# A change to a kernel

A Trainium2 kernel in Tile. Each change is traced through the code before it is run; then its result is given, and at the end why.

## The inputs

From the reference program:

~~~python
D_MODEL = 1024
BATCH = 1
SEQ = 2048
DEPTH = 2
DEC_BATCH = 8
DEC_SEQ = 4
PAST_LEN = 16384
PAGE_SIZE = 128
N_MIXERS = 2
N_ATTN_LAYERS = (DEPTH + 1) // 2
N_LRU_LAYERS = DEPTH // 2
N_HEADS = 8
N_KV_HEADS = 2
HEAD_DIM = D_MODEL // N_HEADS
ATTN_WIDTH = N_HEADS * HEAD_DIM
KV_WIDTH = N_KV_HEADS * HEAD_DIM
N_IDX_HEADS = 16
IDX_DIM = 64
TOPK_MAX = 256
ROPE_THETA = 500000.0
ROT_FRAC = 4
Q_BLOCK = 128
ATTN_SPLITS = (ATTN_WIDTH, KV_WIDTH, KV_WIDTH, N_IDX_HEADS * IDX_DIM, IDX_DIM, N_IDX_HEADS, ATTN_WIDTH)
IN_A = sum(ATTN_SPLITS)
LRU_WIDTH = D_MODEL
N_LRU_BLOCKS = 4
LRU_BLOCK = LRU_WIDTH // N_LRU_BLOCKS
CONV_W = 4
LRU_C = 8.0
EPS = 1e-6
POOL_SLACK = 1.25
kernel_name = "hybrid_dsa_rglru_adaln_step"
F32 = jnp.float32
~~~

The reference program's inputs, by name, type and shape:

~~~text
x_prompt: float32 [1, 2048, 1024]
x_sample: float32 [8, 4, 1024]
cache_k: float32 [1, 1280, 128, 2, 128]
cache_v: float32 [1, 1280, 128, 2, 128]
cache_idx_k: float32 [1, 1280, 128, 64]
state_conv: float32 [1, 8, 3, 1024]
state_h: float32 [1, 8, 1024]
page_table: int32 [8, 128]
c_prompt: float32 [1, 1024]
c_sample: float32 [8, 1024]
norm_g: float32 [2, 1024]
ada_w: float32 [2, 1024, 3072]
ada_b: float32 [2, 3072]
attn_w_in: float32 [1, 1024, 3664]
attn_q_norm: float32 [1, 128]
attn_k_norm: float32 [1, 128]
attn_w_out: float32 [1, 1024, 1024]
lru_w_in: float32 [1, 1024, 2048]
lru_conv_w: float32 [1, 4, 1024]
lru_conv_b: float32 [1, 1024]
lru_w_a: float32 [1, 4, 256, 256]
lru_b_a: float32 [1, 1024]
lru_w_x: float32 [1, 4, 256, 256]
lru_b_x: float32 [1, 1024]
lru_lam: float32 [1, 1024]
lru_w_out: float32 [1, 1024, 1024]
~~~

## The kernel

This version passes the check below. Parts that the changes do not touch are left out, as marked.

~~~python
import math
from contextlib import ExitStack
import numpy as np
import concourse.bass as bass
import concourse.tile as tile
from concourse import mybir
from concourse._compat import with_exitstack
F32 = mybir.dt.float32
F32R = mybir.dt.float32r
BF16 = mybir.dt.bfloat16
I32 = mybir.dt.int32
U32 = mybir.dt.uint32
# ... lines 13 to 15 left out
PSUM = bass.MemoryType.PSUM
DRAM = bass.MemoryType.DRAM
P = 128
D = 1024
S = 2048
NT = S // P
KT = D // P
H = 8
HD = 128
IH = 16
ID = 64
NB = 8
TD = 4
RS = NB * TD
# ... lines 30 to 33 left out
NEG = -1.0e30
# ... lines 35 to 47 left out
def _inv_cdf(p):
    lo, hi = -12.0, 12.0
    for _ in range(200):
# ... lines 51 to 56 left out
def _constants():
    c = {}
    r = np.arange(P)
    c["ident"] = np.eye(P, dtype=np.float32)
    c["causal"] = np.where(r[None, :] <= r[:, None], 0.0, NEG).astype(np.float32)
    z = np.zeros((P, NT), np.float32)
    cf = np.zeros((P, NT), np.float32)
    for t in range(2 * P, S):
# ... lines 65 to 74 left out
    c["s_nm"] = np.where((r[:, None] < 4) & (j4[None, :] < r[:, None]), NEG, 0.0).astype(np.float32)
# ... lines 76 to 82 left out
    for row in range(RS):
# ... lines 84 to 89 left out
    for order in (
        ["ident", "causal", "tk_z", "tk_c", "tk_h", "iota9"],
        ["s_lt", "s_nm", "s_rt", "s_slot", "iota256", "sel0", "s_e9", "one9"],
    ):
        at, cols = {}, 0
# ... lines 95 to 100 left out
_ROPE_P = np.ascontiguousarray(
    _rope_table(np.arange(S)).reshape(NT, P, 64).transpose(1, 0, 2).reshape(P, NT * 64)
)
_ROPE_S = np.ascontiguousarray(np.tile(_rope_table(PAST + np.arange(TD)), (NB, 1)))
# ... lines 105 to 111 left out
def rope(k, eng, z, nh, d, tab, tmp_pool, rows=P):
# ... lines 113 to 115 left out
    t1 = tmp_pool.tile([P, nh, r], F32, tag=f"rp1_{nh * r}", name="rp1")[:rows]
    t2 = tmp_pool.tile([P, nh, r], F32, tag=f"rp2_{nh * r}", name="rp2")[:rows]
# ... lines 118 to 135 left out
def rstd(k, pool, ss, n, rows, cols, tag):
    ms = pool.tile([P, cols], F32, tag=f"ms_{tag}", name="ms")[:rows]
    rs = pool.tile([P, cols], F32, tag=f"rs_{tag}", name="rs")[:rows]
    k.nc.vector.tensor_scalar(ms, ss, 1.0 / n, EPS, ALU.mult, ALU.add)
    k.nc.gpsimd.tensor_tensor(rs, ms, k.mhalf[:rows, :cols], ALU.pow)
# ... lines 141 to 146 left out
def setup(k, ctx, tc):
# ... lines 148 to 159 left out
    nc.vector.tensor_copy(k.ident_r, k.ident)
# ... lines 161 to 169 left out
def cond_t(k, pool, pps):
# ... lines 171 to 174 left out
    nc.scalar.activation(c, c, AF.Silu, bias=0.0, scale=1.0)
    ps = pps.tile([P, 512], F32, tag="z", name="cps")
    for j in range(KT):
        nc.tensor.transpose(ps[:, j * 16 : j * 16 + 9], c[:, j * P : (j + 1) * P], k.ident[:9, :9])
# ... lines 179 to 182 left out
def ada(k, li, pool, wpool, pps):
# ... lines 184 to 186 left out
    for part, name in ((1, "s"), (0, "b"), (2, "gate")):
        for half in range(2):
# ... lines 189 to 196 left out
            rows = pool.tile([41, 512], F32, tag="mrow", name="mrow")
            nc.vector.tensor_tensor(rows, ps[:41, :], ab, ALU.add)
            if name == "s":
                g = pool.tile([41, 512], F32, tag="grow", name="grow")
                nc.scalar.dma_start(g, dram_ap(k.a["norm_g"], li * D + n0, [[0, 41], [1, 512]]))
                nc.vector.scalar_tensor_tensor(rows, rows, k.one9[:41], g, ALU.add, ALU.mult)
            sl = slice(n0, n0 + 512)
            pb = pps.tile([P, 512], F32, tag="z", name="bps")
            nc.tensor.matmul(pb[:RS], k.s_e9[:41, :], rows, start=True, stop=True)
# ... lines 206 to 209 left out
            nc.tensor.matmul(pb[:1], k.sel0[:41, 0:1], rows, start=True, stop=True)
# ... lines 211 to 213 left out
def make_h(k, x, s, b, pool, pps, tpool, eng):
# ... lines 215 to 217 left out
    nc.scalar.activation(h, x, AF.Square, bias=0.0, scale=1.0, accum_out=ss)
# ... lines 219 to 223 left out
    for c in range(2):
        ps = pps.tile([P, 4, P], F32, tag="tr", name="htr")
        for j in range(4):
            nc.tensor.transpose(ps[:, j, :], h[:, (4 * c + j) * P : (4 * c + j + 1) * P], k.ident)
        split_ps(k, hi[:, 4 * c : 4 * c + 4, :], lo[:, 4 * c : 4 * c + 4, :], ps)
    return hi, lo
def load_w(k, src, row_stride, c0, w, wpool, engs, base=0):
    nc = k.nc
    out = []
    for kk in range(0, KT, 2):
# ... lines 234 to 239 left out
        out.append((hi, lo))
# ... lines 241 to 244 left out
    mm(ps, ah, bh, start=start, stop=False)
    mm(ps, ah, bl, start=False, stop=False)
    mm(ps, al, bh, start=False, stop=stop)
def evac_in(k, gi, i, ps, pool, eng):
# ... lines 249 to 251 left out
    rows = slice(i * P, (i + 1) * P)
    if gi == 0:
# ... lines 254 to 257 left out
        nc.scalar.activation(aw, w, AF.Abs, bias=0.0, scale=1.0 / 32.0)
        sg = k.sg_all[:, i, :]
        nc.vector.tensor_scalar(sg, w, 0.0, 2.0, ALU.is_ge, ALU.mult)
        nc.vector.tensor_scalar(sg, sg, -1.0, None, ALU.add)
        rope(k, eng, z, 1, ID, tab, pool)
        nc.sync.dma_start(k.o["ik_prompt"][rows, :], z[:, 0, :])
        off, n = G0 - a, b - G0
    elif gi in (1, 2):
# ... lines 266 to 272 left out
    elif gi in (3, 4, 5):
# ... lines 274 to 276 left out
        if gi == 3:
            nc.scalar.dma_start(k.o["v_prompt"][rows, :], z[:, 2:4, :].rearrange("p h d -> p (h d)"))
        sq = pool.tile([P, nh, HD], F32, tag="sq", name="sq", bufs=1)
        nc.scalar.activation(sq, z[:, :nh, :], AF.Square, bias=0.0, scale=1.0)
# ... lines 281 to 287 left out
        if gi == 3:
            nc.sync.dma_start(k.o["k_prompt"][rows, :], z[:, :nh, :].rearrange("p h d -> p (h d)"))
# ... lines 290 to 295 left out
    nc.scalar.activation(g[:, :n], ps[:, off : off + n], AF.Silu, bias=0.0, scale=1.0)
    c0 = a + off - G0
    nc.scalar.dma_start(k.g_d[i][:, c0 : c0 + n], g[:, :n])
def sample_h(k, li, x, pool, pps, tag):
    nc = k.nc
    ss = pool.tile([P, 2], F32, tag="sh_ss", name="sh_ss")
    for half in range(2):
        junk = pool.tile([P, 512], F32, tag="u", name="junk")
        nc.scalar.activation(junk[:RS], x[half], AF.Square, bias=0.0, scale=1.0, accum_out=ss[:RS, half : half + 1])
# ... lines 305 to 314 left out
    ps = pps.tile([P, KT, RS], F32, tag="tr", name="shps")
    for j in range(KT):
        nc.tensor.transpose(ps[:, j, :], x[j // 4][:, j % 4 * P : (j % 4 + 1) * P], k.ident[:RS, :RS])
# ... lines 318 to 325 left out
    ps = pst[:RS, :]
# ... lines 327 to 331 left out
def sample_evac(k, gi, ps, pool):
# ... lines 333 to 341 left out
    elif gi in (1, 2):
# ... lines 343 to 346 left out
    elif gi in (3, 4, 5):
# ... lines 348 to 353 left out
        nc.scalar.activation(sq, z[:, :nh, :], AF.Square, bias=0.0, scale=1.0)
# ... lines 355 to 371 left out
    nc.scalar.activation(g[:, :n], ps[:, off : off + n], AF.Silu, bias=0.0, scale=1.0)
    c0 = a + off - G0
    nc.sync.dma_start(k.sg_d[:, c0 : c0 + n], g[:, :n])
def sample_scores(k, pool, pps):
    nc = k.nc
    V = nc.vector
# ... lines 378 to 381 left out
    ps = pps.tile([P, 512], F32, tag="st", name="ptps")
    nc.tensor.transpose(ps[:, 0:8], ptf, k.ident[:8, :8])
    V.tensor_copy(k.pages, ps[:, 0:8])
    idx = pool.tile([P, 8, NB], I32, tag="s_idx", name="s_idx", bufs=1)
# ... lines 386 to 391 left out
    for o in range(2):
        for m in range(8):
            c0 = (2 * m + o) * ID
            nc.tensor.transpose(qps[:, o, m, :], qf[:, c0 : c0 + 2 * ID], k.ident[:RS, :RS])
    bd = pool.tile([P, NB, 2, TD, IH], F32, tag="bd", name="bd", bufs=1)
    V.memset(bd, 0.0)
    for par in range(2):
        pr = slice(par * 64, par * 64 + 64)
# ... lines 400 to 408 left out
    V.tensor_tensor(
        wm, k.s_w.unsqueeze(1).to_broadcast([RS, RS, IH]), k.ident[:RS, :RS].unsqueeze(2).to_broadcast([RS, RS, IH]), ALU.mult
    )
    ps = pps.tile([P, 512], F32, tag="st", name="s_wps")
    nc.tensor.matmul(ps, k.ones128[:RS], wm.rearrange("p r h -> p (r h)"), start=True, stop=True)
    wb = pool.tile([P, NB, TD * IH], F32, tag="s_wb", name="s_wb", bufs=1)
    V.tensor_copy(wb.rearrange("p b c -> p (b c)"), ps)
    ps = pps.tile([P, 512], F32, tag="st", name="s_kps")
    nc.tensor.transpose(ps[:ID, 0:RS], k.s_ki[:, 0, :], k.ident[:RS, :RS])
    kn = pool.tile([ID, RS], F32, tag="s_kn", name="s_kn", bufs=1)
    V.tensor_copy(kn, ps[:ID, 0:RS])
    ps = pps.tile([P, 512], F32, tag="sd", name="s_nps")
    for b in range(NB):
# ... lines 422 to 429 left out
    V.tensor_tensor(sn3, sn3, k.s_nm[:TD].unsqueeze(1).to_broadcast([TD, NB, TD]), ALU.add)
    rows = bass.AP(tensor=k.a["cache_idx_k"].tensor, offset=0, ap=[[1024, 1280 * 8], [1, 1024]])
    for b in range(NB):
        for e in range(8):
            raw = pool.tile([P, 1024], F32, tag="s_raw", name="s_raw")
            nc.gpsimd.indirect_dma_start(
                out=raw, out_offset=None, in_=rows, in_offset=bass.IndirectOffsetOnAxis(ap=idx[:, e, b : b + 1], axis=0)
            )
            for g in range(2):
                tp = pps.tile([P, 4, P], F32, tag="st", name="s_tp")
                for j in range(4):
                    nc.tensor.transpose(tp[:, j, :], raw[:, (g * 4 + j) * P : (g * 4 + j + 1) * P], k.ident)
# ... lines 442 to 455 left out
def sample_threshold(k, pool, pps):
    nc = k.nc
    V = nc.vector
    u, cand, m, f, keep = (pool.tile([P, RS], I32, tag=f"st_{x}", name=f"st_{x}", bufs=1) for x in "ucmfk")
    cnt = pool.tile([P, RS], F32, tag="st_cnt", name="st_cnt", bufs=1)
    cn = pool.tile([TD, RS], F32, tag="st_cn", name="st_cn", bufs=1)
    junk = pool.tile([P, P], BF16, tag="st_junk", name="st_junk", bufs=1)
# ... lines 463 to 470 left out
    def total(op, ps):
        V.tensor_tensor(cn, k.SN, fT[:TD], op)
        V.tensor_tensor(cnt[:TD], cnt[:TD], cn, ALU.add)
        nc.tensor.matmul(ps[:, 0:RS], k.ones128, cnt, start=True, stop=True)
        return ps[:, 0:RS]
    def count(op, ps):
        for r in range(RS):
            V.tensor_scalar(junk, k.SC[:, r, :], fT[:, r : r + 1], None, op, ALU.add, accum_out=cnt[:, r : r + 1])
        return total(op, ps)
    def count_top(op, ps):
        V.tensor_tensor(ge, C, fT.unsqueeze(2).to_broadcast([P, RS, 16]), op)
        V.tensor_reduce(cnt, ge, AX.X, ALU.add)
        return total(op, ps)
    def bisect(counter, ps):
        V.memset(u, 0)
        for bit in range(31, -1, -1):
            V.tensor_scalar(cand, u, top if bit == 31 else 1 << bit, None, ALU.bitwise_or)
            to_float(cand)
            V.tensor_scalar(keep, counter(ALU.is_ge, ps), TOPK - 0.5, None, ALU.is_ge)
# ... lines 490 to 494 left out
    ps = pps.tile([P, 512], F32, tag="sd", name="st_ps")
# ... lines 496 to 498 left out
    for hf in range(2):
        V.tensor_tensor(full[:, hf, :], C[:, :, hf * 8 + 7], fT, ALU.is_ge)
# ... lines 501 to 511 left out
    V.tensor_scalar(k.s_need, count(ALU.is_gt, ps4), -1.0, float(TOPK), ALU.mult, ALU.add)
def sample_select(k, pool, pps):
    nc = k.nc
    V = nc.vector
    def t32(name, n=1, dt=F32):
        return pool.tile([P, RS * n], dt, tag=f"ss_{name}", name=f"ss_{name}", bufs=1)
    thr, need = k.sT, k.s_need
    mnew = pool.tile([TD, RS, TD], F32, tag="ss_mnew", name="ss_mnew", bufs=1)
    V.tensor_tensor(
        mnew, k.SN.unsqueeze(2).to_broadcast([TD, RS, TD]), k.ident[:TD, :TD].unsqueeze(1).to_broadcast([TD, RS, TD]), ALU.mult
    )
    new = t32("new", 4)
    ps = pps.tile([P, 512], F32, tag="st", name="ss_nps")
# ... lines 525 to 528 left out
    fl = pool.tile([P, NB], I32, tag="ss_fl", name="ss_fl", bufs=1)
    pc, ph = (pool.tile([P, NB], F32, tag=f"ss_p{x}", name=f"ss_p{x}", bufs=1) for x in "ch")
# ... lines 531 to 536 left out
    for j, x in ((P, ph), (P + 1, pc)):
        V.tensor_copy(R[:, :, j].rearrange("p (b t) -> p b t", t=TD), x.unsqueeze(2).to_broadcast([P, NB, TD]))
# ... lines 539 to 542 left out
    for q in range(4):
        rr = slice(q * HR, (q + 1) * HR)
# ... lines 545 to 547 left out
        V.tensor_tensor(gt, x, bc, ALU.is_gt)
# ... lines 549 to 559 left out
        V.tensor_tensor(rank, rank, need[:, rr].unsqueeze(2).to_broadcast([P, HR, P]), ALU.is_le)
# ... lines 561 to 572 left out
    V.tensor_tensor(ngt3, new3, thr.unsqueeze(2).to_broadcast([P, RS, TD]), ALU.is_gt)
    V.tensor_tensor(neq3, new3, thr.unsqueeze(2).to_broadcast([P, RS, TD]), ALU.is_equal)
    V.tensor_tensor(run, need, teq, ALU.subtract)
    ok = t32("ok")
    for j in range(TD):
        V.scalar_tensor_tensor(ok, run, 0.5, neq3[:, :, j], ALU.is_ge, ALU.mult)
# ... lines 579 to 585 left out
    V.tensor_tensor(ms[:, :RS].rearrange("p (b t) -> p b t", t=TD), npast.rearrange("p (b t) -> p b t", t=TD), rt.to_broadcast([P, NB, TD]), ALU.mult)
    V.tensor_reduce(k.s_np, ms[:, :RS].rearrange("p (b t) -> p b t", t=TD), AX.X, ALU.add)
    V.tensor_scalar(ngt, ngt, -1.0, -NEG, ALU.add, ALU.mult)
    for j in range(TD):
        m4 = ms[:, :RS].rearrange("p (b t) -> p b t", t=TD)
        V.tensor_tensor(m4, ngt3[:, :, j].rearrange("p (b t) -> p b t", t=TD), rt.to_broadcast([P, NB, TD]), ALU.mult)
# ... lines 592 to 594 left out
    for r in range(RS):
        ge = pool.tile([P, 256], F32, tag="ss_ge", name="ss_ge")
        oh = pool.tile([P, 256], BF16, tag="ss_oh", name="ss_oh")
        V.tensor_scalar(ge, k.iota256, base[:, r : r + 1], None, ALU.is_ge)
        V.scalar_tensor_tensor(oh, k.iota256, cum[:, r : r + 1], ge, ALU.is_lt, ALU.mult)
        ps = pps.tile([P, 2, 256], F32, tag="sd", name="ss_ohps")
        for hf in range(2):
            nc.tensor.matmul(ps[:, hf, 0:130], oh[:, hf * P : (hf + 1) * P], R[:, r, :], start=True, stop=True)
        junk = pool.tile([P, P], BF16, tag="ss_junk", name="ss_junk", bufs=1)
        for hf in range(2):
            V.tensor_scalar(junk, ps[:, hf, 0:P], k.s_slot[:, hf : hf + 1], None, ALU.is_le, ALU.add, accum_out=tok[:, hf, r : r + 1])
# ... lines 606 to 610 left out
def sample_attend(k, pool, pps):
    nc = k.nc
    V = nc.vector
    scale = HD ** -0.5
    tr = {}
    for name, src in (("q", k.sq_d), ("g", k.sg_d)):
        ps = pps.tile([P, H, RS], F32, tag="st", name="sa_tp")
        for half in range(2):
            row = pool.tile([P, 512], F32, tag="sa_kT", name="sa_row")[:RS]
            nc.sync.dma_start(row, src[:, half * 512 : half * 512 + 512])
            for h in range(4):
                nc.tensor.transpose(ps[:, half * 4 + h, :], row[:, h * HD : (h + 1) * HD], k.ident[:RS, :RS])
        t = pool.tile([P, H, RS], F32, tag=f"sa_{name}T", name=f"sa_{name}T", bufs=1)
# ... lines 624 to 627 left out
    ps = pps.tile([P, 2, RS], F32, tag="st", name="sa_knp")
    for kv in range(2):
        nc.tensor.transpose(ps[:, kv, :], kn[:, kv, :], k.ident[:RS, :RS])
# ... lines 631 to 636 left out
    for b in range(NB):
        vs = {}
        bt = slice(b * TD, b * TD + TD)
# ... lines 640 to 642 left out
        s_ps = [pps.tile([P, 512], F32, tag="sd", name="sa_s") for _ in range(2)]
# ... lines 644 to 646 left out
        for t in range(TD):
            r = b * TD + t
            ktp = pps.tile([P, 2, 2, P], F32, tag="st", name="sa_ktp")
            for hf in range(2):
# ... lines 651 to 656 left out
                for kv in range(2):
                    nc.tensor.transpose(ktp[:, kv, hf, :], kr[:, kv * HD : (kv + 1) * HD], k.ident)
# ... lines 659 to 665 left out
        row = pool.tile([P, 2, 260], F32, tag="sa_r", name="sa_r")
        mask = pool.tile([P, 256], F32, tag="sa_m", name="sa_m", bufs=1)
        V.tensor_scalar(mask, k.iota256, k.s_np[:, b : b + 1], NEG, ALU.is_ge, ALU.mult)
        mx = pool.tile([P, 2], F32, tag="sa_mx", name="sa_mx")
        sm = pool.tile([P, 2], F32, tag="sa_sm", name="sa_sm")
        for kv in range(2):
            V.tensor_tensor(row[:, kv, 0:256], s_ps[kv][:, 0:256], mask, ALU.add)
            V.tensor_tensor(row[:, kv, 256:260], s_ps[kv][:, 256:260], k.s_new[:, b, :], ALU.add)
        V.tensor_reduce(mx, row, AX.X, ALU.max)
        V.tensor_scalar(mx, mx, -scale, None, ALU.mult)
        for kv in range(2):
            nc.scalar.activation(row[:, kv, :], row[:, kv, :], AF.Exp, bias=mx[:, kv : kv + 1], scale=scale, accum_out=sm[:, kv : kv + 1])
# ... lines 678 to 681 left out
        for kv in range(2):
            for hf in range(2):
                nc.tensor.transpose(pp[:, kv, hf, :], row[:, kv, hf * P : (hf + 1) * P], k.ident)
            nc.tensor.transpose(pn[:TD, kv, :], row[:, kv, 256:260], k.ident)
# ... lines 686 to 704 left out
        for kv in range(2):
            nc.tensor.transpose(ot[:, kv].rearrange("p t h -> p (t h)"), o[:, kv, :], k.ident)
# ... lines 707 to 713 left out
def phase_a(k):
    nc, tc = k.nc, k.tc
    with ExitStack() as es:
        pool = es.enter_context(tc.tile_pool(name="a_w", bufs=2))
        sp = es.enter_context(tc.tile_pool(name="a_s", bufs=1, side="right"))
        k.sT = sp.tile([P, RS], F32, tag="sT", name="sT")
        k.s_need = sp.tile([P, RS], F32, tag="s_need", name="s_need")
        k.pages = sp.tile([P, NB], F32, tag="pages", name="pages")
        k.ones128 = sp.tile([P, P], F32, tag="ones128", name="ones128")
        nc.gpsimd.memset(k.ones128, 1.0)
        k.s_rows = sp.tile([P, 2, RS], I32, tag="s_rows", name="s_rows")
        k.s_np = sp.tile([P, NB], F32, tag="s_np", name="s_np")
        k.s_new = sp.tile([P, NB, TD], F32, tag="s_new", name="s_new")
        k.s_ki = sp.tile([RS, 1, ID], F32, tag="s_ki", name="s_ki")
        k.s_w = sp.tile([RS, IH], F32, tag="s_w", name="s_w")
        wpool = es.enter_context(tc.tile_pool(name="a_wt", bufs=4))
        bc = es.enter_context(tc.tile_pool(name="a_bc", bufs=1))
        pps = es.enter_context(tc.tile_pool(name="a_ps", bufs=2, space=PSUM))
# ... lines 732 to 743 left out
        with tc.tile_pool(name="a_ada", bufs=2) as ap:
# ... lines 745 to 756 left out
        with tc.tile_pool(name="a_sc", bufs=2, side="right") as scp:
# ... lines 758 to 763 left out
        with tc.tile_pool(name="a_st", bufs=2, side="right") as ssp:
            sample_threshold(k, ssp, pps)
        with tc.tile_pool(name="a_ss", bufs=1, side="right") as ssp:
# ... lines 767 to 770 left out
        for hf in range(2):
            hs = []
            if hf == 1:
                with tc.tile_pool(name="a_ada1", bufs=1, side="right") as ap:
                    ada(k, 1, ap, wpool, pps)
                    with tc.tile_pool(name="a_sa", bufs=2, side="right") as ssp:
                        sample_attend(k, ssp, pps)
            for i in range(hf * half, (hf + 1) * half):
                x = pool.tile([P, D], F32, tag="x", name="x")
                nc.sync.dma_start(x, k.a["x_prompt"][i * P : (i + 1) * P, :])
                hs.append(make_h(k, x, s_bc, b_bc, pool, pps, tpool, nc.vector if hf else nc.gpsimd))
            for gi, (a, b) in enumerate(GROUPS):
# ... lines 783 to 785 left out
                for n in range(half):
                    i = hf * half + n
                    ps = pps.tile([P, 512], F32, tag="z", name="zps")
                    for kk in range(KT):
                        hi, lo = hs[n]
# ... lines 791 to 797 left out
def widths(n):
    out = []
    at = 0
    while n - at > 512:
        w = 384 if n - at == 640 else 512
        out.append((at, w))
        at += w
    out.append((at, n - at))
    return out
def prep_keys(k, kt, pool, pd):
    nc = k.nc
    rows = slice(kt * P, (kt + 1) * P)
    kv = pool.tile([P, 2, HD], F32, tag="kload", name="kload")
    nc.sync.dma_start(kv, k.o["k_prompt"][rows, :].rearrange("p (h d) -> p h d", h=2))
    nc.scalar.dma_start(k.v_sb[kt], k.o["v_prompt"][rows, :])
    ik = pool.tile([P, 2, ID], F32, tag="ikload", name="ikload")
    for j in range(2):
        nc.sync.dma_start(ik[:, j, :], k.o["ik_prompt"][rows, :])
    ps = pd.tile([P, 4, P], F32, tag="dots", name="kps")
    for j in range(2):
        nc.tensor.transpose(ps[:, j, :], kv[:, j, :], k.ident)
    nc.tensor.transpose(ps[:, 2, :], ik.rearrange("p a d -> p (a d)"), k.ident)
    kc = slice(kt * P, (kt + 1) * P)
# ... lines 821 to 831 left out
    ps = pd.tile([P, 4, P], F32, tag="dots", name="qips")
# ... lines 833 to 836 left out
def indexer(k, tiles, scores, pool, spool, pd):
    nc = k.nc
    units = [(qt, c, w) for qt in tiles for c, w in widths((qt + 1) * P)]
    qT, sc = {}, {}
    todo = [(qt, hh) for qt in tiles for hh in range(4)]
# ... lines 842 to 845 left out
    def head(u, h):
        qt, c, w = units[u]
        if qt not in sc:
            sc[qt] = spool.tile([P, S], F32, tag="score", name="score")
            scores.append(sc[qt])
        acc = sc[qt][:, c : c + w]
        q = qT[qt, h // 4][:, h % 4, :]
        ps = pd.tile([P, 512], F32, tag="dots", name="dots")
        nc.tensor.matmul(ps[:, :w], q, k.ki_hi[:, c : c + w], start=True, stop=False)
        nc.tensor.matmul(ps[:, :w], q, k.ki_lo[:, c : c + w], start=False, stop=True)
        eng, tag, bufs = (nc.gpsimd, "relu_g", 2) if h < GP_HEADS else (nc.vector, "relu", 3)
        r = pool.tile([P, 512], F32, tag=tag, name="relu", bufs=bufs)
        nc.scalar.activation(r[:, :w], ps[:, :w], AF.Relu, bias=0.0, scale=1.0)
# ... lines 859 to 870 left out
    for u, (qt, c, w) in enumerate(units):
        for n, h in enumerate(range(GP_HEADS, IH)):
# ... lines 873 to 883 left out
def topk(k, tiles, scores, pool, mpool, spool):
    nc = k.nc
    V = nc.vector
    G = len(tiles)
# ... lines 888 to 891 left out
    for j, qt in enumerate(tiles):
        n = min(512, qt * P)
        V.bn_stats(st[:, j, :], scores[j][:, :n])
# ... lines 895 to 897 left out
    t0, t1 = tiles[0], tiles[-1] + 1
    V.tensor_tensor(sl, sd, k.tk_c[:, t0:t1], ALU.mult)
    cur = pool.tile([P, 2, G], F32, tag="tk_cur", name="tk_cur")
    T, cnt = cur[:, 0, :], cur[:, 1, :]
    V.tensor_tensor(T, sd, k.tk_z[:, t0:t1], ALU.mult)
    V.tensor_tensor(T, T, mv[:, :, 0], ALU.add)
    lo = pool.tile([P, 2, G], F32, tag="tk_lo", name="tk_lo")
    hi = pool.tile([P, 2, G], F32, tag="tk_hi", name="tk_hi")
    V.memset(lo, 0.0)
    V.memset(lo[:, 1, :], 1.0e9)
    V.memset(hi, 0.0)
    V.memset(hi[:, 1, :], -1.0e9)
# ... lines 910 to 921 stand in the diff
        V.copy_predicated(lo, up.to_broadcast([P, 2, G]), cur)
        V.copy_predicated(hi, dn.to_broadcast([P, 2, G]), cur)
        V.scalar_tensor_tensor(tn, cnt, mid, sl, ALU.subtract, ALU.mult)
        V.tensor_tensor(tn, tn, T, ALU.add)
        V.tensor_tensor(den, lo[:, 1, :], hi[:, 1, :], ALU.subtract)
        V.reciprocal(rec, den)
        V.scalar_tensor_tensor(fr, lo[:, 1, :], mid, rec, ALU.subtract, ALU.mult)
        V.tensor_tensor(dh, hi[:, 0, :], lo[:, 0, :], ALU.subtract)
        V.tensor_tensor(fr, fr, dh, ALU.mult)
        V.tensor_tensor(fr, fr, lo[:, 0, :], ALU.add)
        V.tensor_scalar(br[:, 0, :], den, 1.0e8, None, ALU.is_lt)
        V.copy_predicated(tn, br[:, 0, :], fr)
        V.tensor_scalar(e, cnt, mid, None, ALU.subtract)
        V.tensor_tensor(e, e, e, ALU.mult)
# ... lines 936 to 977 stand in the diff
    u, cand, m, f, keep = (pool.tile([P, G], I32, tag=f"tx_{x}", name=f"tx_{x}", bufs=1) for x in "ucmfk")
    cnt = pool.tile([P, G], F32, tag="tx_cnt", name="tx_cnt", bufs=1)
    V.memset(u, 0)
    top = -(1 << 31)
    def to_float(src):
        V.tensor_scalar(m, src, 31, None, ALU.arith_shift_right)
        V.tensor_scalar(m, m, -1, top, ALU.bitwise_xor, ALU.bitwise_or)
        V.tensor_tensor(f, src, m, ALU.bitwise_xor)
    for bit in range(31, -1, -1):
        V.tensor_scalar(cand, u, top if bit == 31 else 1 << bit, None, ALU.bitwise_or)
        to_float(cand)
# ... lines 989 to 1011 stand in the diff
    q = pool.tile([P, 4, HD], F32, tag="qload", name="qload")
    nc.sync.dma_start(q, k.q_d[qt][:, cols].rearrange("p (h d) -> p h d", d=HD))
    u = Ctx()
    u.qt, u.kv, u.mask, u.cols = qt, kv, mask, cols
    u.g = pool.tile([P, 512], F32, tag="gload", name="gload")
    nc.sync.dma_start(u.g, k.g_d[qt][:, cols])
    ps = pps.tile([P, 4, P], F32, tag="t", name="qps")
    for j in range(4):
        nc.tensor.transpose(ps[:, j, :], q[:, j, :], k.ident)
    u.qh = pool.tile([P, 4, P], F32R, tag="qTh", name="qTh")
    u.ql = pool.tile([P, 4, P], F32R, tag="qTl", name="qTl")
    split_ps(k, u.qh, u.ql, ps)
    u.sums = pool.tile([P, 4], F32, tag="sums", name="sums")
    return u
def attend_scores(k, u, j, pool, spool, pqk):
# ... lines 1027 to 1033 stand in the diff
        mm3(k, s[:, :w], (u.qh[:, j, :], u.ql[:, j, :]), (k.kT_hi[:, u.kv, c : c + w], k.kT_lo[:, u.kv, c : c + w]), True, True)
        nm = pool.tile([P, 1], F32, tag="mx", name="mx", bufs=4)
        nc.vector.tensor_tensor_reduce(
            sp[:, c : c + w], s[:, :w], u.mask[:, c : c + w], 1.0, -3.0e38 if mx is None else mx, ALU.add, ALU.max, nm
        )
        mx = nm
    neg = pool.tile([P, 1], F32, tag="neg", name="neg", bufs=4)
    nc.gpsimd.tensor_scalar(neg, mx, -scale, 0.0, ALU.mult, ALU.add)
    nc.scalar.activation(sp[:, :L], sp[:, :L], AF.Exp, bias=neg, scale=scale, accum_out=u.sums[:, j : j + 1])
    return sp
def attend_values(k, u, j, sp, pool, pps, po):
# ... lines 1045 to 1047 left out
    for k0 in range(0, u.qt + 1, 4):
        n = min(4, u.qt + 1 - k0)
        pt_ps = pps.tile([P, 4, P], F32, tag="t", name="pt_ps")
        for i in range(n):
            nc.tensor.transpose(pt_ps[:, i, :], sp[:, (k0 + i) * P : (k0 + i + 1) * P], k.ident)
# ... lines 1053 to 1059 left out
    if j == 3:
# ... lines 1061 to 1063 left out
        for h in range(4):
            c = slice(h * HD, (h + 1) * HD)
            nc.vector.scalar_tensor_tensor(og[:, c], u.o[:, h, :], rs[:, h : h + 1], u.g[:, c], ALU.mult, ALU.mult)
        nc.scalar.dma_start(k.o_d[u.qt][:, u.cols], og)
def phase_b(k):
    nc, tc = k.nc, k.tc
    with ExitStack() as es:
        pool = es.enter_context(tc.tile_pool(name="b_w", reuse_waits="tile", bufs=2))
        kp = es.enter_context(tc.tile_pool(name="b_k", reuse_waits="tile", bufs=1))
        spool = es.enter_context(tc.tile_pool(name="b_s", reuse_waits="tile", bufs=4))
        mpool = es.enter_context(tc.tile_pool(name="b_m", reuse_waits="tile", bufs=4))
        pd = es.enter_context(tc.tile_pool(name="b_pd", reuse_waits="tile", bufs=3, space=PSUM))
        pqk = es.enter_context(tc.tile_pool(name="b_pqk", reuse_waits="tile", bufs=2, space=PSUM))
        pps = es.enter_context(tc.tile_pool(name="b_pt", reuse_waits="tile", bufs=2, space=PSUM))
        po = es.enter_context(tc.tile_pool(name="b_po", reuse_waits="tile", bufs=1, space=PSUM))
        k.kT_hi = kp.tile([P, 2, S], F32R, tag="kT_hi", name="kT_hi")
        k.kT_lo = kp.tile([P, 2, S], F32R, tag="kT_lo", name="kT_lo")
        k.ki_hi = kp.tile([P, S], F32R, tag="ki_hi", name="ki_hi")
        k.ki_lo = kp.tile([P, S], F32R, tag="ki_lo", name="ki_lo")
        k.v_sb = [kp.tile([P, 256], F32, tag=f"v{i}", name=f"v{i}") for i in range(NT)]
        def run(tiles, masks):
            todo = [(qt, kv, mk) for qt, mk in zip(tiles, masks) for kv in range(2)]
            units = [attend_unit(k, *todo[0], pool, pps)]
            last = None
            for n in range(4 * len(todo)):
                u = units[n // 4]
                sp = attend_scores(k, u, n % 4, pool, spool, pqk)
                if n % 4 == 2 and n // 4 + 1 < len(todo):
                    units.append(attend_unit(k, *todo[n // 4 + 1], pool, pps))
                if last:
                    attend_values(k, *last, pool, pps, po)
                last = (u, n % 4, sp)
# ... lines 1096 to 1098 left out
        def merge(*parts):
            at = [[0, n, total] for n, (_, total) in enumerate(parts) if total]
# ... lines 1101 to 1108 left out
        masks = []
        for qt in (0, 1):
            mk = mpool.tile([P, S], BF16, tag="mask", name="mask")
            if qt:
                nc.gpsimd.memset(mk[:, :P], 0.0)
            nc.gpsimd.tensor_copy(mk[:, qt * P : (qt + 1) * P], k.causal)
            masks.append(mk)
        ready = 0
        scores = None
        before = None
# ... lines 1119 to 1125 stand in the diff
                parts.append((run(*before), 8 * sum(t + 1 for t in before[0])))
            old = scores
            if gi + 1 < len(groups):
                for i in range(ready, groups[gi + 1][-1] + 1):
                    prep_keys(k, i, pool, pd)
                ready = max(ready, groups[gi + 1][-1] + 1)
                scores = []
                n = sum(4 * w for t in groups[gi + 1] for _, w in widths((t + 1) * P))
# ... lines 1134 to 1146 stand in the diff
    srcs = [
        (k.a["lru_conv_w"], 0), (k.a["lru_conv_w"], D), (k.a["lru_conv_w"], 2 * D), (k.a["lru_conv_w"], 3 * D),
        (k.a["lru_conv_b"], 0), (k.a["lru_b_a"], 0), (k.a["lru_b_x"], 0), (k.a["lru_lam"], 0),
    ]
    for j, (t, off) in enumerate(srcs):
        nc.sync.dma_start(rows[:, j, :], dram_ap(t, off, [[P, 8], [1, P]]))
    ps = pps.tile([P, 512], F32, tag="t", name="lcps")
    for j in range(8):
        nc.tensor.transpose(ps[:, j * 8 : j * 8 + 8], rows[:, j, :], k.ident[:8, :8])
    cols = k.lp.tile([P, 8, 8], F32, tag="lcols", name="lcols")
    nc.vector.tensor_copy(cols, ps[:, :64].rearrange("p (j f) -> p j f", f=8))
    k.cw = [cols[:, j, :] for j in range(4)]
    k.cb = cols[:, 4, :]
    k.hba = k.lp.tile([P, 8], F32, tag="hba", name="hba")
    k.hbx = k.lp.tile([P, 8], F32, tag="hbx", name="hbx")
    nc.vector.tensor_scalar(k.hba, cols[:, 5, :], 0.5, None, ALU.mult)
    nc.vector.tensor_scalar(k.hbx, cols[:, 6, :], 0.5, None, ALU.mult)
    lam = cols[:, 7, :]
    e = pool.tile([P, 8], F32, tag="lam_e", name="lam_e")
    nc.scalar.activation(e, lam, AF.Abs, bias=0.0, scale=1.0)
    nc.scalar.activation(e, e, AF.Exp, bias=0.0, scale=-1.0)
    den = pool.tile([P, 8], F32, tag="lam_d", name="lam_d")
    nc.vector.tensor_scalar(den, e, 2.0, None, ALU.add)
    nc.vector.reciprocal(den, den)
    y = pool.tile([P, 8], F32, tag="lam_y", name="lam_y")
    nc.vector.tensor_tensor(y, e, den, ALU.mult)
    w = pool.tile([P, 8], F32, tag="lam_w", name="lam_w")
    nc.vector.tensor_tensor(w, y, y, ALU.mult)
    acc = pool.tile([P, 8], F32, tag="lam_a", name="lam_a")
    nc.vector.tensor_scalar(acc, w, 1.0 / 17.0, 1.0 / 15.0, ALU.mult, ALU.add)
    for n in (13, 11, 9, 7, 5, 3, 1):
        nc.vector.tensor_tensor(acc, acc, w, ALU.mult)
        nc.vector.tensor_scalar(acc, acc, 1.0 / n, None, ALU.add)
    nc.vector.tensor_tensor(acc, acc, y, ALU.mult)
    m = pool.tile([P, 8], F32, tag="lam_m", name="lam_m")
    nc.vector.tensor_scalar(m, lam, -1.0, 0.0, ALU.mult, ALU.max)
    nc.vector.tensor_scalar(acc, acc, 4.0, None, ALU.mult)
    k.ql = k.lp.tile([P, 8], F32, tag="ql", name="ql")
    nc.vector.scalar_tensor_tensor(k.ql, m, 2.0, acc, ALU.mult, ALU.add)
# ... lines 1186 to 1190 left out
        for dt, tag, bufs in ((F32, "wraw", 5), (F32R, "whi", 10), (F32R, "wlo", 10))
# ... lines 1192 to 1198 left out
def to_T(k, src, act, n, pps):
    nc = k.nc
    hi, lo = act
    for c in range(2):
        ps = pps.tile([P, 4, P], F32, tag="tr", name="tps")
        for j in range(4):
            nc.tensor.transpose(ps[:, j, :], src[:, (4 * c + j) * P : (4 * c + j + 1) * P], k.ident)
        split_ps(k, hi[:, 4 * c : 4 * c + 4, n * P : (n + 1) * P], lo[:, 4 * c : 4 * c + 4, n * P : (n + 1) * P], ps)
def sample_out(k, li, ps, half, x, y, pool):
    nc = k.nc
    sl = slice(half * 512, half * 512 + 512)
    g = pool.tile([P, 512], F32, tag="u", name="so_g")
# ... lines 1211 to 1225 stand in the diff
    nc.vector.tensor_copy(k.s_h0, ps[:, :, 24:32])
def sample_lru(k, nb, ps_in, gemm_gate, pool):
    nc = k.nc
    V = nc.vector
    def t(name, dt=F32):
        return pool.tile([P, 2, RS], dt, tag=f"sl_{name}", name=f"sl_{name}", bufs=1)
    gg, xc, r, i, rc = (t(x) for x in ("gg", "xc", "r", "i", "rc"))
    xh, xl = t("xh", F32R), t("xl", F32R)
    fs = slice(nb * 2, nb * 2 + 2)
    nc.scalar.activation(gg, ps_in[:, 1], AF.Tanh, bias=0.0, scale=0.5)
# ... lines 1236 to 1246 left out
    for j in range(2):
        f = nb * 2 + j
        fc = slice(f, f + 1)
        nc.scalar.activation(r[:, j, :], ps_ri[:, 0, j, :], AF.Tanh, bias=k.hba[:, fc], scale=0.5)
        nc.scalar.activation(i[:, j, :], ps_ri[:, 1, j, :], AF.Tanh, bias=k.hbx[:, fc], scale=0.5)
        nc.scalar.activation(r[:, j, :], r[:, j, :], AF.Tanh, bias=k.ql[:, fc], scale=k.ql[:, fc])
    V.tensor_scalar(rc, r, 1.0, None, ALU.add)
    V.reciprocal(rc, rc)
    nc.scalar.activation(r, r, AF.Sqrt, bias=0.0, scale=1.0)
# ... lines 1256 to 1270 left out
def sample_state_out(k, pool, pps):
    nc = k.nc
    co = pool.tile([P, D], F32, tag="row", name="se_co", bufs=4)
    ho = pool.tile([P, D], F32, tag="row", name="se_ho", bufs=4)
    for f in range(KT):
        ps = pps.tile([P, 512], F32, tag="z", name="seps")
        ce = pool.tile([P, 24], F32, tag="se_c", name="se_c")
        nc.vector.tensor_copy(ce.rearrange("p (b j) -> p b j", j=3), k.s_xb[:, f, :, 4:7])
        nc.tensor.transpose(ps[:24, 0:P], ce, k.ident)
        nc.tensor.transpose(ps[:NB, P : 2 * P], k.s_h0[:, f, :], k.ident)
        nc.vector.tensor_copy(co[:24, f * P : (f + 1) * P], ps[:24, 0:P])
        nc.vector.tensor_copy(ho[:NB, f * P : (f + 1) * P], ps[:NB, P : 2 * P])
    nc.sync.dma_start(k.o["conv_sample"], co[:24])
    nc.sync.dma_start(k.o["h_sample"], ho[:NB])
def phase_c(k):
    nc, tc = k.nc, k.tc
    V = nc.vector
    with ExitStack() as es:
        one = es.enter_context(tc.tile_pool(name="c_1", bufs=1))
# ... lines 1290 to 1297 left out
        k.s_xb = one.tile([P, KT, NB, 7], F32, tag="s_xb", name="s_xb")
# ... lines 1299 to 1310 left out
        def row_gemm(act, weight, half, sample):
            ps = [px.tile([P, 512], F32, tag="zo", name="ops") for _ in range(4)]
            pss = pz.tile([P, 512], F32, tag="z", name="sops") if sample else None
            for kk in range(KT):
# ... lines 1315 to 1317 left out
                for n in range(4):
                    sl = slice(n * P, (n + 1) * P)
# ... lines 1320 to 1326 left out
                o = pool.tile([P, D], F32, tag="row", name="o", bufs=4)
# ... lines 1328 to 1330 left out
        def out_proj(ch, act):
            tiles = [ch * 4 + n for n in range(4)]
            if ch == 0:
                s_x = [pool.tile([P, 515], F32, tag="xb", name="s_x")[:RS, :512] for _ in range(2)]
                for half in range(2):
                    nc.sync.dma_start(s_x[half], k.a["x_sample"][:, half * 512 : half * 512 + 512])
            x1 = [pool.tile([P, D], F32, tag="row", name="x1", bufs=4) for _ in tiles]
            for half in range(2):
                sl = slice(half * 512, half * 512 + 512)
                ps, pss = row_gemm(act, k.a["attn_w_out"], half, k.ogT if ch == 0 else None)
                with tc.high_priority(offset=AHEAD):
                    for n, i in enumerate(tiles):
# ... lines 1343 to 1353 left out
        def norm(ch, act, x1):
            for n, x in enumerate(x1):
                nc.scalar.dma_start(k.x1_d[ch * 4 + n], x)
                junk = pool.tile([P, D], BF16, tag="junk", name="junk", bufs=1)
                ss = pool.tile([P, 1], F32, tag="ss", name="ss")
                nc.scalar.activation(junk, x, AF.Square, bias=0.0, scale=1.0, accum_out=ss)
# ... lines 1360 to 1363 left out
        def lru(ch, nb, hT, uT):
            sample = ch == 0
            sps = px.tile([P, 2, 2, 2, RS], F32, tag="zo", name="sps") if sample else None
            def columns(part):
                ps = [pz.tile([P, 512], F32, tag="z", name="zps") for _ in range(2)]
# ... lines 1369 to 1381 left out
            for j, ps in enumerate(columns(0)):
# ... lines 1383 to 1388 left out
                nc.scalar.activation(xc, xb[:, 3:515], AF.Identity, bias=k.cb[:, f : f + 1], scale=k.cw[3][:, f : f + 1])
# ... lines 1390 to 1395 left out
                xcs.append((xc, xh, xl))
            for ps in columns(1):
                th = pool.tile([P, 512], F32, tag="th", name="thg")
                nc.scalar.activation(th, ps, AF.Tanh, bias=0.0, scale=0.5)
                g = pool.tile([P, 512], F32, tag="gg", name="gg", bufs=2)
                V.scalar_tensor_tensor(g, th, 1.0, ps, ALU.add, ALU.mult)
                gs.append(g)
            if nb == 3 and ch + 1 < NC:
                nxt.append(load_o(ch + 1))
            wg = [
                load_split(k, wpool, dram_ap(k.a[n], nb * 65536, [[256, P], [P * 256, 2], [1, 256]]), q)
                for q, n in enumerate(("lru_w_a", "lru_w_x"))
# ... lines 1408 to 1416 left out
            for j in range(2):
                f = nb * 2 + j
                fc = slice(f, f + 1)
                th = []
                for q, hb in ((0, k.hba), (1, k.hbx)):
# ... lines 1422 to 1424 left out
                    nc.scalar.activation(t, ps, AF.Tanh, bias=hb[:, fc], scale=0.5)
                    th.append(t)
                xc = xcs[j][0]
                u = pool.tile([P, 512], F32, tag="u", name="u")
                nc.scalar.activation(u, th[0], AF.Tanh, bias=k.ql[:, fc], scale=k.ql[:, fc])
# ... lines 1430 to 1432 left out
                nc.scalar.activation(u, u, AF.Sqrt, bias=0.0, scale=1.0)
# ... lines 1434 to 1445 left out
        def lru_out(ch, half, uT):
            sl = slice(half * 512, half * 512 + 512)
# ... lines 1448 to 1462 left out
        NC = S // 512
# ... lines 1464 to 1481 left out
        ps = ptr.tile([P, 4, P], F32, tag="tr", name="endps")
        for r in range(3):
            nc.tensor.transpose(ps[:8, r, :], tail[:, :, r], k.ident)
        nc.tensor.transpose(ps[:8, 3, :], hst, k.ident)
# ... lines 1486 to 1500 left out
_INS = [
    "x_prompt", "x_sample", "cache_k", "cache_v", "cache_idx_k", "state_conv", "state_h", "page_table",
# ... lines 1503 to 1505 left out
_SHAPES = {
    "x_prompt": (S, D), "x_sample": (RS, D), "c_prompt": (1, D), "c_sample": (NB, D),
    "cache_k": (1280 * 128, 256), "cache_v": (1280 * 128, 256), "cache_idx_k": (1280 * 128, 64),
}
_OUTS = [
    ("y_prompt", (S, D), (1, S, D)), ("y_sample", (RS, D), (NB, TD, D)),
    ("k_prompt", (S, 256), (1, 1, S, 2, HD)), ("v_prompt", (S, 256), (1, 1, S, 2, HD)),
    ("ik_prompt", (S, ID), (1, 1, S, ID)),
    ("k_sample", (RS, 256), (1, NB, TD, 2, HD)), ("v_sample", (RS, 256), (1, NB, TD, 2, HD)),
    ("ik_sample", (RS, ID), (1, NB, TD, ID)),
    ("conv_prompt", (3, D), (1, 1, 3, D)), ("h_prompt", (1, D), (1, 1, D)),
    ("conv_sample", (NB * 3, D), (1, NB, 3, D)), ("h_sample", (NB, D), (1, NB, D)),
]
def kernel(**inputs):
# ... lines 1520 to 1531 left out
    for name, shape, _ in _OUTS:
# ... lines 1533 to 1536 left out
    return tuple(r.results[0][f"out_{name}"].reshape(shape) for name, _, shape in _OUTS)
~~~

## The check

Each version is built for the chip and then run in the instruction-level simulator with its race detector on. The run must end, and the outputs must be finite and agree with the reference within bounds. A version can fail by a data race, a semaphore race, a deadlock, NaN or inf, wrong values, a read of memory that it has not written, or a refusal by the build. The simulator fills memory that was never written with NaN and refuses most reads of bytes that still belong to an earlier tile. Tile gives a tile its slot at its first write; tiles of one tag take their slots in the order in which the code first writes them, while other ready work may be reordered; a deadlock over slots is found when the kernel is built. The race detector takes semaphore waits and drains, with what follows from them, as order. Queue order serves between TensorE's matmuls and transposes, except in the row-tile case below; on another engine it does not order a compute instruction's write after an earlier compute instruction's read, whatever the distance. It also counts as data races, when nothing orders them, two engines on one PSUM bank and 32-partition quadrant, reads included; two matmuls from different row tiles of one tiling mode into one bank and quadrant; and two Pool instructions in which different Q7 cores both read or both write the same 16 partitions, the cores being counted from each operand's start partition. A wait on an engine's compute instruction covers its earlier compute instructions. Most reads of SBUF or PSUM bytes last written under another tensor's name are refused, padding included.

## Change 1, to the kernel above

~~~diff
--- before.py
+++ after.py
@@ -910,12 +910,12 @@
     mid = TOPK - 3.5
     up, dn, br, bad = (pool.tile([P, 1, G], I32, tag=f"tk_{x}", name=f"tk_{x}") for x in ("up", "dn", "br", "bad"))
     den, rec, fr, dh, tn, e = (small(x) for x in ("den", "rec", "fr", "dh", "tn", "e"))
-    junk = pool.tile([P, S], BF16, tag="tk_junk", name="tk_junk", bufs=1)
+    masks = [mpool.tile([P, S], BF16, tag="mask", name="mask") for _ in tiles]
     sgn = small("sgn")
     for _ in range(TK_ROUNDS - 1):
         for j, qt in enumerate(tiles):
             L = (qt + 1) * P
-            nc.scalar.activation(junk[:, :L], scores[j][:, :L], AF.Sign, bias=T[:, j : j + 1], scale=-1.0, accum_out=sgn[:, j : j + 1])
+            nc.scalar.activation(masks[j][:, :L], scores[j][:, :L], AF.Sign, bias=T[:, j : j + 1], scale=-1.0, accum_out=sgn[:, j : j + 1])
         V.scalar_tensor_tensor(cnt, sgn, -0.5, k.tk_h[:, t0:t1], ALU.mult, ALU.add)
         V.tensor_scalar(up[:, 0, :], cnt, mid, None, ALU.is_ge)
         V.tensor_scalar(dn[:, 0, :], cnt, mid, None, ALU.is_lt)
@@ -936,42 +936,45 @@
         V.tensor_scalar(bad[:, 0, :], e, 14.0, None, ALU.is_gt)
         V.copy_predicated(T, bad[:, 0, :], tn)
     r, r1, tf, tx, ok = (small(x) for x in ("r", "r1", "tf", "tx", "ok"))
-    masks = []
     for j, qt in enumerate(tiles):
         L = (qt + 1) * P
-        y = spool.tile([P, S], F32, tag="tk_y", name="tk_y", bufs=1)
-        V.tensor_scalar(junk[:, :L], scores[j][:, :L], T[:, j : j + 1], None, ALU.is_ge, ALU.add, accum_out=cnt[:, j : j + 1])
-        V.scalar_tensor_tensor(y[:, :L], junk[:, :L], NEG, scores[j][:, :L], ALU.mult, ALU.add)
+        mk = masks[j][:, :L]
+        V.tensor_scalar(mk, scores[j][:, :L], T[:, j : j + 1], None, ALU.is_ge, ALU.add, accum_out=cnt[:, j : j + 1])
         rj, r1j = r[:, j : j + 1], r1[:, j : j + 1]
         V.tensor_scalar(rj, cnt[:, j : j + 1], -1.0, float(TOPK), ALU.mult, ALU.add)
         V.tensor_scalar(r1j, rj, 1.0, None, ALU.add)
         m9 = pool.tile([P, 9], F32, tag="tk_m9", name="tk_m9")
         V.tensor_copy(m9[:, 0:1], T[:, j : j + 1])
-        V.max(m9[:, 1:9], y[:, :L])
+        m16 = pool.tile([P, 2, 8], F32, tag="tk_m16", name="tk_m16")
+        for n, c in enumerate(range(0, L, S // 2)):
+            c = slice(c, min(L, c + S // 2))
+            y = spool.tile([P, S // 2], F32, tag="tk_y", name="tk_y", bufs=1)[:, : c.stop - c.start]
+            V.scalar_tensor_tensor(y, mk[:, c], NEG, scores[j][:, c], ALU.mult, ALU.add)
+            V.max(m9[:, 1:9] if L <= S // 2 else m16[:, n, :], y)
+        if L > S // 2:
+            V.max(m9[:, 1:9], m16.rearrange("p a b -> p (a b)"))
         pick = pool.tile([P, 9], F32, tag="tk_pick", name="tk_pick")
         V.scalar_tensor_tensor(pick, k.iota9, rj, m9, ALU.is_equal, ALU.mult, accum_out=tf[:, j : j + 1])
         V.scalar_tensor_tensor(pick, k.iota9, r1j, m9, ALU.is_equal, ALU.mult, accum_out=tx[:, j : j + 1])
-        mk = mpool.tile([P, S], BF16, tag="mask", name="mask")
-        V.tensor_scalar(mk[:, :L], scores[j][:, :L], tf[:, j : j + 1], NEG, ALU.is_lt, ALU.mult)
-        masks.append(mk)
+        V.tensor_scalar(mk, scores[j][:, :L], tf[:, j : j + 1], NEG, ALU.is_lt, ALU.mult)
     V.tensor_tensor(ok, tx, tf, ALU.is_lt)
     V.scalar_tensor_tensor(ok, r, 0.0, ok, ALU.is_ge, ALU.mult)
     V.scalar_tensor_tensor(ok, r, 7.0, ok, ALU.is_le, ALU.mult)
     nbad = small("nbad", w=1)
     V.tensor_reduce(nbad, ok, AX.X, ALU.add)
     V.tensor_scalar(nbad, nbad, -1.0, float(G), ALU.mult, ALU.add)
-    return masks, (nbad, junk, y)
-def topk_check(k, tiles, scores, masks, state, pool, pqk):
-    nc = k.nc
-    nbad, junk, y = state
+    return masks, nbad
+def topk_check(k, tiles, scores, masks, nbad, pool, spool, pqk):
+    nc = k.nc
     ps = pqk.tile([P, 512], F32, tag="s", name="flagps")
     nc.tensor.matmul(ps[0:1, 0:1], nbad, k.ones, start=True, stop=True)
     flag = pool.tile([1, 1], I32, tag="tk_flag", name="tk_flag")
     nc.vector.tensor_copy(flag, ps[0:1, 0:1])
     rv = nc.values_load(flag[0:1, 0:1], engines=[mybir.EngineType.DVE], min_val=0, max_val=P * len(tiles))
+    tmp = spool.tile([P, S // 2], F32, tag="tk_y", name="tk_y", bufs=1)
     with k.tc.If(rv > 0):
-        topk_exact(k, tiles, scores, masks, pool, junk, y)
-def topk_exact(k, tiles, scores, masks, pool, junk, tmp):
+        topk_exact(k, tiles, scores, masks, pool, tmp)
+def topk_exact(k, tiles, scores, masks, pool, tmp):
     nc = k.nc
     V = nc.vector
     G = len(tiles)
@@ -989,23 +992,28 @@
         for j, qt in enumerate(tiles):
             L = (qt + 1) * P
             V.tensor_scalar(
-                junk[:, :L], scores[j][:, :L], f.bitcast(F32)[:, j : j + 1], None, ALU.is_ge, ALU.add, accum_out=cnt[:, j : j + 1]
+                masks[j][:, :L], scores[j][:, :L], f.bitcast(F32)[:, j : j + 1], None, ALU.is_ge, ALU.add, accum_out=cnt[:, j : j + 1]
             )
         V.tensor_scalar(keep, cnt, TOPK - 0.5, None, ALU.is_ge)
         V.copy_predicated(u, keep, cand)
     to_float(u)
     T = f.bitcast(F32)
+    carry = pool.tile([P, 1], F32, tag="tx_carry", name="tx_carry", bufs=1)
     need = pool.tile([P, G], F32, tag="tx_need", name="tx_need", bufs=1)
     for j, qt in enumerate(tiles):
         L = (qt + 1) * P
         x, mk, t = scores[j][:, :L], masks[j][:, :L], T[:, j : j + 1]
-        V.tensor_scalar(junk[:, :L], x, t, None, ALU.is_gt, ALU.add, accum_out=cnt[:, j : j + 1])
+        V.tensor_scalar(mk, x, t, None, ALU.is_gt, ALU.add, accum_out=cnt[:, j : j + 1])
         V.tensor_scalar(need[:, j : j + 1], cnt[:, j : j + 1], -1.0, float(TOPK), ALU.mult, ALU.add)
         V.tensor_scalar(mk, x, t, None, ALU.is_equal)
-        V.tensor_tensor_scan(tmp[:, :L], mk, mk, 0.0, ALU.add, ALU.bypass)
-        V.scalar_tensor_tensor(tmp[:, :L], tmp[:, :L], need[:, j : j + 1], mk, ALU.is_le, ALU.mult)
-        V.scalar_tensor_tensor(tmp[:, :L], x, t, tmp[:, :L], ALU.is_gt, ALU.add)
-        V.tensor_scalar(mk, tmp[:, :L], -1.0, -NEG, ALU.add, ALU.mult)
+        for c in range(0, L, S // 2):
+            c = slice(c, min(L, c + S // 2))
+            y = tmp[:, : c.stop - c.start]
+            V.tensor_tensor_scan(y, mk[:, c], mk[:, c], carry if c.start else 0.0, ALU.add, ALU.bypass)
+            V.tensor_copy(carry, y[:, -1:])
+            V.scalar_tensor_tensor(y, y, need[:, j : j + 1], mk[:, c], ALU.is_le, ALU.mult)
+            V.scalar_tensor_tensor(y, x[:, c], t, y, ALU.is_gt, ALU.add)
+            V.tensor_scalar(mk[:, c], y, -1.0, -NEG, ALU.add, ALU.mult)
 def attend_unit(k, qt, kv, mask, pool, pps):
     nc = k.nc
     cols = slice(kv * 512, kv * 512 + 512)
@@ -1027,7 +1035,7 @@
     nc = k.nc
     L = (u.qt + 1) * P
     scale = HD ** -0.5
-    sp = spool.tile([P, S], F32, tag="sp", name="sp", bufs=2)
+    sp = spool.tile([P, S], F32, tag="sp", name="sp", bufs=3)
     mx = None
     for c, w in widths(L):
         s = pqk.tile([P, 512], F32, tag="s", name="s")
@@ -1119,7 +1127,7 @@
         now = (groups[0], masks)
         for gi, tiles in enumerate(groups):
             if gi:
-                masks, state = topk(k, tiles, scores, pool, mpool, spool)
+                masks, nbad = topk(k, tiles, scores, pool, mpool, spool)
                 now = (tiles, masks)
             parts = []
             if before:
@@ -1134,13 +1142,13 @@
                 parts.append((indexer(k, groups[gi + 1], scores, pool, spool, pd), n))
             merge(*parts)
             if gi:
-                topk_check(k, tiles, old, masks, state, pool, pqk)
+                topk_check(k, tiles, old, masks, nbad, pool, spool, pqk)
+            if gi == 3:
+                rows = spool.tile([P, S // 2], F32, tag="tk_y", name="lrows", bufs=1)
+                lru_consts(k, rows[:8].rearrange("p (a b) -> p a b", a=8), pool, pps)
+                rows = spool.tile([P, S // 2], F32, tag="tk_y", name="lrows", bufs=1)
+                sample_lru_state(k, rows[: NB * 3], rows[32 : 32 + NB], pps)
             before = now
-            if gi == 3:
-                y = spool.tile([P, S], F32, tag="tk_y", name="lrows", bufs=1)
-                lru_consts(k, y[:8, :D].rearrange("p (a b) -> p a b", a=8), pool, pps)
-                y = spool.tile([P, S], F32, tag="tk_y", name="lrows", bufs=1)
-                sample_lru_state(k, y[: NB * 3].rearrange("p (a b) -> p a b", a=2), pps)
         merge((run(*before), 1))
 def lru_consts(k, rows, pool, pps):
     nc = k.nc
@@ -1211,15 +1219,14 @@
     nc.sync.dma_start(g[:RS], k.s_ada[li, "gate"][:, sl])
     nc.vector.tensor_tensor(g[:RS], ps[:RS, :], g[:RS], ALU.mult)
     nc.vector.tensor_tensor(y, g[:RS], x, ALU.add)
-def sample_lru_state(k, rows, pps):
-    nc = k.nc
-    cs, hs = rows[:, 0, :], rows[:NB, 1, :]
+def sample_lru_state(k, cs, hs, pps):
+    nc = k.nc
     nc.sync.dma_start(cs, k.a["state_conv"])
     nc.sync.dma_start(hs, k.a["state_h"])
     ps = pps.tile([P, 512], F32, tag="t", name="slps")[:, : KT * 32].rearrange("p (f c) -> p f c", f=KT)
     for f in range(KT):
         nc.tensor.transpose(ps[:, f, 0:24], cs[:, f * P : (f + 1) * P], k.ident[:24, :24])
-        nc.tensor.transpose(ps[:, f, 24:32], hs[:, f * P : (f + 1) * P], k.ident[:8, :8])
+        nc.tensor.transpose(ps[:, f, 24:32], hs[:, f * P : (f + 1) * P], k.ident[32:40, 32:40])
     k.s_old = k.lp.tile([P, KT, NB, 3], F32, tag="s_old", name="s_old")
     nc.vector.tensor_copy(k.s_old, ps[:, :, 0:24].rearrange("p f (b j) -> p f b j", j=3))
     k.s_h0 = k.lp.tile([P, KT, NB], F32, tag="s_h0", name="s_h0")
~~~

### Trace

1. The hunks, in order.
- `topk`: `junk` is removed. `masks` (tag `mask`, `mpool`, bufs=4) are made early and take the `Sign` output on ScalarE.
- `topk` tail: `tk_y` shrinks to [128, 1024] fp32 and is used per chunk. `m16` is new. `state` becomes `nbad`.
- `topk_check`: a new `tmp` of tag `tk_y`, bufs=1, is made before `tc.If`.
- `topk_exact`: `masks` serve as scratch, the scan is chunked, and `carry` is new.
- `attend_scores`: `sp` goes from 2 to 3 slots.
- `phase_b`: renames. `lrows` becomes [128, 1024], and `hs` becomes `rows[32:40]`.
- `sample_lru_state`: the second transpose reads partitions 32 to 39 with `k.ident[32:40, 32:40]` and writes the same tile `slps`.

2. SBUF space per partition. Removing `junk` frees 2048 × 2 = 4096 bytes. Shrinking `tk_y` frees 8192 − 4096 = 4096 bytes. `sp` adds 8192 bytes. `m16` adds 64 bytes × 2 slots and `carry` adds one padded word. The net growth is a few hundred bytes at most. The total cannot be formed from the printed lines.

3. Do early mask writes deadlock on slots? The sizes in `groups` are left out. In trip gi, `topk` writes this group's masks while the masks of `before` are still unread, since `run(*before)` is traced after `topk`. That was so before the change too: `mk` was first written inside `topk`, ahead of `run(*before)`. The live count is unchanged, two groups in four slots. The slots taken belong to group gi−2, whose readers in `run` were traced in trip gi−1, before this `topk`. The first write now comes from ScalarE and comes earlier within `topk`. It still depends only on work traced earlier, so no cycle forms.

4. Mask contents in `topk`. `Sign` writes `masks[j][:, :L]` and only `accum_out=sgn` is used. `V.tensor_scalar(mk, ..., ALU.is_ge, ...)` then overwrites it with 0/1, and the chunk loop reads `mk[:, c]`. The last line writes the final 0/NEG mask. Every read covers columns below L that were just written under the name `mask`. The ScalarE to VectorE hand-over goes through tracked tile accesses.

5. The chunk loop by hand, with S // 2 = 1024.
- qt = 2, L = 384: one chunk 0:384, and `V.max` goes to `m9[:, 1:9]`. `m16` stays untouched.
- qt = 7, L = 1024: one chunk, `L <= S // 2` holds, direct write.
- qt = 8, L = 1152: chunks 0:1024 and 1024:1152 fill `m16[:, 0]` and `m16[:, 1]`, then the top 8 of 16 is taken.
- qt = 15, L = 2048: chunks 0:1024 and 1024:2048.

Both halves of `m16` are written whenever it is read. The top 8 of a row lie within the union of each chunk's top 8, so `m9` is unchanged. Each `y` is released after its `V.max`, in VectorE program order, so one slot suffices.

6. `topk_exact` values. The bisection writes `masks[j][:, :L]` as scratch, and the final loop rebuilds each mask whole. For L = 1152, chunk 0 scans from 0.0 and `V.tensor_copy(carry, y[:, -1:])` saves the running tie count before `y` is overwritten. Chunk 1024:1152 starts from `carry`. `mk[:, c]` is replaced only for the chunk just scanned, so chunk 1 still reads the `is_equal` bits. The next j starts with `c.start` = 0 and ignores the old `carry`. The result equals the single scan.

7. Can `tmp` get its slot? Its first write is the scan inside the `If`. The previous `tk_y` tile is the last `y` of `topk`, whose last reader, `V.max`, is traced well before the block, so the slot is free. `carry` and `need` are made inside the block. After it, `lrows` takes the slot at gi = 3, and the next `topk` takes it otherwise. Each tile is written before it is read. `lru_consts` gets `rows[:8]` as [8, 8, 128], 1024 columns, which the eight DMAs fill.

8. `sample_lru_state`, operands. `cs` is `rows[:24]` and `hs` is `rows[32:40]`, both 1024 wide and disjoint. `k.ident[32:40, 32:40]` is an 8 × 8 identity on partitions 32 to 39. Both operands start at partition 32. The Trainium skill, "TensorE: Matmul & The Clock Gate", states that the row tile position follows the start partition of the SBUF operands and may be 0, 32, 64 or 96. The instruction is legal and its values are right. It runs in row tile 32.

9. Do two row tiles now write one bank? `ps` is `pps.tile([P, 512], F32, tag="t", name="slps")`, 2048 bytes, one bank, of which 256 columns are used.
- f = 0: the `cs` transpose (24 rows, partitions 0 to 23, row tile 0) writes columns 0:24 on 128 partitions. The `hs` transpose (8 rows, partitions 32 to 39, row tile 32) writes columns 24:32 on 128 partitions.
- f = 3: columns 96:120 and 120:128.
- f = 7: columns 224:248 and 248:256.

Both contractions are at most 32 rows and both outputs span 128 partitions, so the two share one tiling mode and all four quadrants. Before the change, `hs = rows[:NB, 1, :]` started at partition 0, in the same row tile as `cs`.

10. Does anything order them? The columns are disjoint, so no data dependency joins them. The first `hs` transpose waits on the `state_h` DMA, which says nothing about completion of the `cs` transpose. The loop holds no semaphore wait or drain on TensorE. Tile gives these two TensorE instructions, which write one tile, queue order only, and the check does not accept queue order across row tiles of one tiling mode in one bank and quadrant. The Trainium skill, "PSUM — Partial Sum Buffer", states that different row tiles cannot access one bank at the same time, that software must synchronise them, and that such writes raise the collision error. Reordering by the scheduler does not help, since all 16 transposes target the one bank with no wait between them. The lines run unconditionally at gi = 3. The pair is a bank conflict.

11. `sp` with three slots only loosens reuse. `sp[:, :L]` is written before it is read, as before. Moving `before = now` below the `gi == 3` block changes nothing those calls use.

12. Weighing. The masks, chunking and `carry` close on the printed lines. A refusal for space remains possible, since the total is not available, but the growth is tiny. The cross-row-tile writes into `slps` are certain once the run reaches gi = 3, and nothing earlier in the run was found to fail. The forecast is a data race on that PSUM bank, between the `cs` and `hs` transposes.

Verdict before the run: it fails with a data race (chance of passing: 10 in 100).

### Result

The version failed with a data race.

~~~text
PsumBankConflict: PSUM bank conflict (core 0): PE WRITE(slps_18400) and the earlier PE WRITE(slps_18400) both use PSUM bank 6, partitions 0-31, and nothing orders them: the earlier instruction is PE instruction #6767 and engine PE is only synchronized with PE instructions through #6759. PSUM collision: two Tensor Engine matmuls from different row tiles (stationary operands at SBUF partitions 32 and 0, tiling mode 32x128) write the same PSUM bank quadrant (partitions 0-127 and 0-127) without ordering. The PE array runs different row tiles of one tiling mode concurrently; on trn2 this is NRT error 1004 (PSUM_COLLISION) at 4 or more fp32 columns per matmul and silently wrong sums at 1-2 columns.
Prior Instruction I-18402 :  PE Matmult wait:S[DMAHW4_49]>=1056 out=[dt.float32@slps_18400_set+24:[[512, 128], [1, 8]]] in=[dt.float32@const_60_set+10048:[[313, 8], [1, 8]], dt.float32@lrows_18397_set+32768:[[1024, 8], [1, 128]]] start_tensor_calc=True stop_tensor_calc=True is_transpose=True tile_size=(32, 128) tile_position=(32, 0) 
Current Instruction I-18403 :  PE Matmult out=[dt.float32@slps_18400_set+32:[[512, 128], [1, 24]]] in=[dt.float32@const_60_set:[[313, 24], [1, 24]], dt.float32@lrows_18397_set+128:[[1024, 24], [1, 128]]] start_tensor_calc=True stop_tensor_calc=True is_transpose=True tile_size=(32, 128) tile_position=(0, 0) 
~~~

## Trying a fix

Step 9 found it. Prior `slps+24` is the `hs` transpose of f = 0 from `lrows+32768`, partition 32; current `slps+32` is the `cs` transpose of f = 1, partition 0. Giving each row tile its own bank supplies the separation.

~~~diff
--- before.py
+++ after.py
@@ -1225,11 +1225,12 @@
     nc.sync.dma_start(hs, k.a["state_h"])
     ps = pps.tile([P, 512], F32, tag="t", name="slps")[:, : KT * 32].rearrange("p (f c) -> p f c", f=KT)
+    hps = pps.tile([P, 512], F32, tag="t", name="shps")[:, : KT * NB].rearrange("p (f b) -> p f b", f=KT)
     for f in range(KT):
         nc.tensor.transpose(ps[:, f, 0:24], cs[:, f * P : (f + 1) * P], k.ident[:24, :24])
-        nc.tensor.transpose(ps[:, f, 24:32], hs[:, f * P : (f + 1) * P], k.ident[32:40, 32:40])
+        nc.tensor.transpose(hps[:, f, :], hs[:, f * P : (f + 1) * P], k.ident[32:40, 32:40])
     k.s_old = k.lp.tile([P, KT, NB, 3], F32, tag="s_old", name="s_old")
     nc.vector.tensor_copy(k.s_old, ps[:, :, 0:24].rearrange("p f (b j) -> p f b j", j=3))
     k.s_h0 = k.lp.tile([P, KT, NB], F32, tag="s_h0", name="s_h0")
-    nc.vector.tensor_copy(k.s_h0, ps[:, :, 24:32])
+    nc.vector.tensor_copy(k.s_h0, hps)
 def sample_lru(k, nb, ps_in, gemm_gate, pool):
     nc = k.nc
~~~

Tag `t` has two slots, so `slps` and the second tile hold different banks and no row tile shares one. The slot `lcps` used is free after its VectorE copy, which also orders its transposes. PSUM stays at 3 + 2 + 2 + 1 = 8 banks. Both tiles live together need both slots; each has its own copy, so no cycle forms. The remaining risk is a fault in later code that this one hid. Chance of passing: 88 in 100.

The patched version passed the check.

The run confirms the cure: with the `hs` transposes in `shps`, no bank takes unordered writes from two row tiles, and nothing later in the run failed (not run on a chip). It makes neither series of transposes wait for the other and keeps the smaller `lrows`. What it gives up is a spare slot: `slps` and `shps` hold both slots of tag `t` at once. The passing build shows that the tiles fit in PSUM; the one bank counted for `po` rests on left-out lines.

## Why change 1 failed

The Trainium skill, "PSUM — Partial Sum Buffer", states the rule and the run agrees: different row tiles may not access one bank at once, and software must order them. In the original kernel `rows[:NB, 1, :]` started at partition 0, so both transposes shared a row tile and queue order served.

A chip would be harmed where the writes overlap: the same page reports error 1004 at 4 or more fp32 columns per matmul, and these write 8 and 24 (not run on a chip).

The trace in hindsight. Steps 9 and 10 decided it. One sentence of step 10 is too broad: it says the loop holds no semaphore wait on TensorE, but I-18402 carries `wait:S[DMAHW4_49]>=1056`, and the step itself says that the first `hs` transpose waits on a DMA. The step's later phrase "with no wait between them" holds only for waits of one transpose on another. The DMA wait stands before I-18402 and does not order it against I-18403, so the verdict holds.

The reported pair crosses two trips of the loop; step 10 did not single it out but covered it with "all 16 transposes target the one bank".

Step 2 could not form the space total, and step 3 rested on the left-out `groups`. The build went through, which settles both the space and the slot doubts. The pass of the patched version, which keeps the mask, chunk and `carry` edits, agrees with steps 4, 5 and 7; whether `topk_exact` ran, on which step 6 bears, is not shown.

To carry over. When an edit moves a matmul or transpose operand of fewer than 128 rows to another start partition, list the TensorE writes into the same PSUM bank and 32-partition quadrant. Check that those of one tiling mode share a row tile, or that a wait or drain which covers the earlier write stands before the later one.
